# A change to a kernel

A Trainium2 kernel in Tile. Each change is traced through the code before it is run; then its result is given, and at the end why.

## The inputs

From the reference program:

~~~python
D_MODEL = 2048
BATCH = 1
SEQ = 512
DEPTH = 1
CHUNK = 64
N_META = 16
Q_BLOCK = 128
N_BRANCH = 2
BRANCH_WIDTH = D_MODEL // 2
HD_A = 128
H_A = BRANCH_WIDTH // HD_A
KV_A = H_A // 2
ROT_A = HD_A // 4
H_IDX = D_MODEL // 128
D_IDX = 64
ROT_IDX = D_IDX // 4
TOPK_MAX = 256
DK_B = 128
H_B = BRANCH_WIDTH // DK_B
DV_B = BRANCH_WIDTH // H_B
ROPE_THETA = 500000.0
EPS = 1e-6
SPLIT_SIZES = (H_A * HD_A, KV_A * HD_A, KV_A * HD_A, BRANCH_WIDTH,
               H_IDX * D_IDX, D_IDX, H_IDX,
               H_B * DK_B, H_B * DK_B, H_B * DV_B, BRANCH_WIDTH,
               N_BRANCH * D_MODEL)
N_IN = sum(SPLIT_SIZES)
kernel_name = "hybrid_dsa_hgrn2_gated_merge"
_drawn_inputs = setup_inputs
def setup_inputs(seed: int = 0) -> dict:
    key = jax.random.key(seed)
    ks = jax.random.split(key, 12)
    f32 = jnp.float32
    D = D_MODEL
    return {
        "x": jax.random.normal(ks[0], (BATCH, SEQ, D), f32),
        "meta_tokens": jax.random.normal(ks[1], (N_META, D), f32),
        "hgrn_lb_logits": 0.1 * jax.random.normal(ks[2], (DEPTH + 1, H_B * DK_B), f32),
        "norm_g": 1.0 + 0.02 * jax.random.normal(ks[3], (DEPTH, D), f32),
        "w_in": jax.random.normal(ks[4], (DEPTH, D, N_IN), f32) * D ** -0.5,
        "q_norm_g": 1.0 + 0.02 * jax.random.normal(ks[5], (DEPTH, HD_A), f32),
        "k_norm_g": 1.0 + 0.02 * jax.random.normal(ks[6], (DEPTH, HD_A), f32),
        "idx_k_norm_g": 1.0 + 0.02 * jax.random.normal(ks[7], (DEPTH, D_IDX), f32),
        "hgrn_out_norm_g": 1.0 + 0.02 * jax.random.normal(ks[8], (DEPTH, DV_B), f32),
        "w_branch": jax.random.normal(ks[9], (DEPTH, N_BRANCH, BRANCH_WIDTH, D), f32) * BRANCH_WIDTH ** -0.5,
        "w_out": jax.random.normal(ks[10], (DEPTH, D, D), f32) * D ** -0.5,
    }
def setup_inputs(seed=0):
    import zlib
    import numpy as np
    out = dict(_drawn_inputs(seed))
    spreads = {}
    factors = {'meta_tokens': 2.792,
     'hgrn_lb_logits': 8.0,
     'norm_g': 5.187,
     'q_norm_g': 8.0,
     'k_norm_g': 8.0,
     'idx_k_norm_g': 8.0,
     'hgrn_out_norm_g': 8.0}
    for name, (base, spread) in spreads.items():
        noise = np.random.default_rng([zlib.crc32(name.encode()), seed]).standard_normal(out[name].shape)
        drawn = base * np.exp(spread * noise) if base else spread * noise
        out[name] = __import__('jax').numpy.asarray(drawn.astype(out[name].dtype))
    for name, factor in factors.items():
        out[name] = (out[name] * factor).astype(out[name].dtype)
    return out
~~~

## The kernel

This version passes the check below. Parts that the changes do not touch are left out, as marked.

~~~python
from contextlib import ExitStack
import numpy as np
import concourse.bass as bass
import concourse.tile as tile
from concourse import mybir
from concourse._compat import with_exitstack
F32 = mybir.dt.float32
F32R = mybir.dt.float32r
BF16 = mybir.dt.bfloat16
U8 = mybir.dt.uint8
AF = mybir.ActivationFunctionType
OP = mybir.AluOpType
# ... lines 13 to 27 left out
WAIT = object()
# ... lines 29 to 33 left out
LAT = 180.0
# ... lines 35 to 39 left out
HA, HB, HC, HD = 0, 1, 2, 3
# ... lines 41 to 44 left out
class Core:
    def __init__(self, nc):
        self.nc = nc
        self.clk = {"pe": 0.0, "act": 0.0, "dve": 0.0, "pool": 0.0}
        self.wr = {}
        self.ac = {}
# ... lines 51 to 62 left out
        self.clk[eng] = e
# ... lines 64 to 88 left out
    def tr(self, out, in_, ident):
        self.nc.tensor.transpose(out, in_, ident)
        return self.at("pe", 107.0, [out], [in_])
    def act(self, out, in_, f, **kw):
        self.nc.scalar.activation(out, in_, f, **kw)
        outs = [out] + ([kw["accum_out"]] if "accum_out" in kw else [])
        ins = [in_] + [v for v in kw.values() if not isinstance(v, (int, float)) and v is not kw.get("accum_out")]
        c = 190 if "accum_out" in kw and self.more["act"] else 0
        return self.at("act", 60 + 0.833 * self.n(in_) + c, outs, ins)
    def tt(self, out, a, b, op):
        self.nc.vector.tensor_tensor(out, a, b, op=op)
        return self.at("dve", 65 + 1.042 * self.n(out), [out], [a, b])
# ... lines 101 to 127 left out
class Slots:
    def __init__(self, core, pool, tags, shape, space):
        self.core, self.pool, self.shape = core, pool, shape
        self.free = list(tags)
# ... lines 132 to 137 left out
    def get(self, name, dt=F32, home=None):
        assert self.free, "out of " + name
        now = self.core.clk["pe"]
        res = lambda x: int(x[1:]) % 4
        def key(x):
# ... lines 143 to 145 left out
            if home is None:
                return (wait, self.order.index(res(x)), self.last[x][0])
            return (wait + (0.0 if res(x) == home else 1500.0), self.last[x][0])
        t = min(self.free, key=key)
        self.free.remove(t)
        self.peak = max(self.peak, self.total - len(self.free))
        self.k += 1
        a = self.pool.tile(self.shape, dt, name=f"{name}_{self.k}", tag=t)
        nm = a.tensor.name
        self.tag[nm] = t
        self.core.ac[nm] = self.last[t]
        return a
    def put(self, *aps, late=0.0):
        for a in aps:
            nm = a.tensor.name
            t = self.tag.pop(nm)
# ... lines 162 to 167 stand in the diff
        for t in tags:
            self.last[t] = (self.core.clk["pe"], "pe")
@with_exitstack
def hybrid_kernel(ctx, tc, x, meta, vecs, w_in, rows, w_branch, w_out,
                  ident_d, tab_q, tab_a, tab_i, masks_d, out):
# ... lines 173 to 175 left out
    wp = ctx.enter_context(tc.tile_pool(name="weights", bufs=1))
    sp = ctx.enter_context(tc.tile_pool(name="slots", bufs=1))
    cp = ctx.enter_context(tc.tile_pool(name="consts", bufs=1))
    pp = ctx.enter_context(tc.tile_pool(name="psum", bufs=1, space=bass.MemoryType.PSUM))
    E = Core(nc)
    S = Slots(E, sp, [f"s{i}" for i in range(NSLOT)], [128, T], None)
    for i in range(NSLOT):
        sp.tile([128, T], F32, name=f"home{i}", tag=f"s{i}")
    B1 = Slots(E, pp, [f"b{i}" for i in range(6)], [128, 512], None)
    B2 = Slots(E, pp, ["c0"], [128, 2, 512], None)
    tasks, hold = [], []
    class Task:
        def __init__(self, gen, prio):
            self.gen, self.prio, self.t, self.done = gen, prio, 0.0, False
        def step(self):
# ... lines 191 to 196 left out
            if r is WAIT:
# ... lines 198 to 200 left out
    def spawn(gen, prio=1):
        t = Task(gen, prio)
        i = len(tasks)
        while i and tasks[i - 1].prio > prio:
            i -= 1
        tasks.insert(i, t)
        return t
    def pump(limit=3000.0):
        moved = True
        while moved:
            moved = False
            for t in list(tasks):
                now = E.clk["pe"]
                if t.prio > 5 and hold:
                    continue
                lim = limit if t.prio < 5 else 1200.0
                if t.t + MARGIN <= now and E.clk["dve"] < now + lim and E.clk["act"] < now + limit:
                    if not t.done and t.step():
                        moved = True
                        break
    def finish(t):
        while not t.done:
            pump(1e9)
# ... lines 224 to 228 left out
            else:
                assert any(u.step() for u in list(tasks)), "stuck"
    need = [2]
    def bank(name, ready=False):
        while len(B1.free) <= need[0] or ready and min(B1.last[t][0] for t in B1.free) > E.clk["pe"]:
            yield WAIT
        return B1.get(name)
    def pair(name, keep=0):
        while len(B2.free) <= keep:
            yield WAIT
        return B2.get(name)
    def ready():
        return sum(S.last[t][0] <= E.clk["pe"] for t in S.free)
    def slots(name, n=1, dt=F32, home=None):
        return [S.get(name, dt, home) for _ in range(n)]
    def slot(name, dt=F32, home=None):
        return S.get(name, dt, home)
    def lead(home, byte, turn=False):
        return (64 * home + byte + (DPO if turn else -DIST)) % 256 // 4
    X = {}
    blocks = [("m", NM, 0)] + [(b, 128, NM + 128 * b) for b in range(4)]
    def load_x(b, q):
        X[b] = slots("x", 4)
# ... lines 252 to 264 left out
    for c in range(2):
        s = wp.tile([128, 1088], F32, name=f"xm{c}", tag=f"wh{c}")[:, :1024]
        nc.sync.dma_start(s[:NM, :], meta[:, 1024 * c:1024 * c + 1024])
# ... lines 268 to 285 stand in the diff
        yield E.clk["pe"] + 3000.0
        for li, m in enumerate(LEVELS):
# ... lines 288 to 295 left out
    class Job:
        def __init__(self, kind, c0, nc_, meta=False, mv=None, kts=KT, done=None, req=None, n=0, pre=None):
            self.kind, self.c0, self.ncols, self.meta, self.kts = kind, c0, nc_, meta, kts
            self.done, self.req, self.n, self.pre = done, req, n, pre
# ... lines 300 to 302 left out
            for k0 in range(0, kts, step):
                ch = {"job": self, "k0": k0, "nk": step, "c0": c0, "ncols": nc_, "i": len(stream)}
                stream.append(ch)
                self.chunks.append(ch)
                ch["prep"] = len(preps_)
                preps_.append(ch)
    class Pair:
        def __init__(self, kind, c0, c1, k0, k1, nk, ncols, n=0, w=256, f=AF.Copy, done=None):
            self.kind, self.c0, self.n, self.done, self.nk, self.ncols = kind, c0, n, done, nk, ncols
            self.w, self.f = w, f
            self.meta, self.pre, self.req = False, None, None
            self.raw = {}
            for nm, c, k in (("11", c0, k0), ("21", c1, k0), ("22", c1, k1), ("12", c0, k1)):
                ch = self.raw[nm] = {"job": self, "k0": k, "nk": nk, "c0": c, "ncols": ncols, "i": len(stream)}
                stream.append(ch)
            self.ops = []
            for nm in ("11", "s2", "12", "s3", "s1", "22", "s4"):
                op = {"pair": self, "name": nm, "prep": len(preps_)}
                preps_.append(op)
                self.ops.append(op)
# ... lines 323 to 326 left out
    def load_chunk(ch):
        j, i = ch["job"], ch["i"]
# ... lines 329 to 394 left out
    def sum_1(pr):
        if not hasattr(pr, "s1"):
            load_upto(pr.raw["22"]["i"])
            pr.s1 = wp.tile([128, 1024], F32, name=f"sum1_{pr.raw['11']['i']}", tag="s1")
            E.tt(pr.s1, pr.raw["21"]["raw"], pr.raw["22"]["raw"], OP.add)
    def sum_2(pr):
        if not hasattr(pr, "s2"):
            pr.s2 = wp.tile([128, 1024], F32, name=f"sum2_{pr.raw['11']['i']}", tag="s2")
            E.tt(pr.s2, pr.s1, pr.raw["11"]["raw"], OP.add)
    def sum_3(pr):
        if not hasattr(pr, "s3"):
            pr.s3 = pr.raw["21"]["raw"]
            E.dma_add(pr.s3, pr.raw["11"]["raw"])
    def sum_4(pr):
        if not hasattr(pr, "s4"):
            pr.s4 = pr.raw["12"]["raw"]
            E.dma_add(pr.s4, pr.s2)
    def prep_op(k, op):
        pr, nm = op["pair"], op["name"]
        first = pr.raw["11"]["i"]
        load_upto(first + (0 if nm == "11" else 2 if nm == "s2" else 3))
        raw = {c: ch["raw"] for c, ch in pr.raw.items() if "raw" in ch}
        if nm in raw:
            src = raw[nm]
        else:
            for f in (sum_1, sum_2, sum_3, sum_4)[:int(nm[1]) if nm != "s1" else 1]:
                f(pr)
            src = {"s1": pr.s1, "s2": pr.s2, "s3": raw["21"], "s4": raw["12"]}[nm]
        home, half = HOME[nm]
        if pr.kind == "out":
            h, l = hi_lo(k, src, 1024, lead(0, MRES[MOP[nm]], True))
        else:
            h, l = hi_lo(k, src, 1024, lead(home, 1056 * half + 4 * (264 - pr.w)), 0 * (nm == "22"))
        w = pr.ncols
        op["h"], op["l"] = cut([h], w), cut(l, w)
        used = {"s3": 2, "22": 3, "s4": 4}.get(nm)
# ... lines 431 to 436 left out
    def turn_done():
        turned[0] -= 1
# ... lines 439 to 445 stand in the diff
        E.tt(lbt[:, :, 2], l1, lbt[:, :, 0], OP.subtract)
        yield E.act(lbt[:, :, 1:3], lbt[:, :, 1:3], AF.Exp)
# ... lines 448 to 453 left out
        turns["slots"] = slots("turns", 2)
        for n, o, nb, t in (("q", 64, 4, turns["slots"][0]), ("k", 128, 5, turns["slots"][1])):
            t = turns[n] = t[:, :64 * nb].rearrange("p (b d) -> p b d", b=nb)
# ... lines 457 to 463 stand in the diff
        p = NM if b == "m" else 128
        for c in range(4):
            xs, ac = X[b][c][:p, :512], st[b][:p, c:c + 1]
            if c % 2:
                E.dve([junk[c % 2], st[b]], [xs], 512, lambda v: v.scalar_tensor_tensor(
                    junk[c % 2][:p, :512], xs, 1.0, xs, op0=OP.mult, op1=OP.mult, accum_out=ac))
            else:
                E.act(junk[c % 2][:p, :512], xs, AF.Square, accum_out=ac)
# ... lines 472 to 481 left out
    hH, hL = [], []
# ... lines 483 to 487 left out
    def prep(half, kt):
        if half == 0:
            hH.append(slot("hH", F32R, (HA, HB)[kt // 8]))
            hL.append(slot("hL", F32R, (HA, HB)[kt // 8]))
        bs = ((("m", 0, 1)), (2, 3))[half]
        pb = B1.get("px")
        n = (272, 256)[half]
        for b in bs:
            p = NM if b == "m" else 128
            if b == "m":
                o = bass.AP(pb.tensor, pb.offset, [list(pb.ap[0]), [264, 2], [1, 8]])
            else:
                o = pb[:, 128 * (b % 2) + 8 - 8 * half:128 * (b % 2) + 136 - 8 * half]
            E.tr(o, X[b][kt // 4][:p, 128 * (kt % 4):128 * (kt % 4) + 128], ident[:p, :p])
        c = slice(272 * half, 272 * half + n)
        g = cvec[:, kt:kt + 1]
        E.act(hH[kt][:, c], pb[:, :n], AF.Copy, scale=g)
        E.stt(hL[kt][:, c], pb[:, :n], g, hH[kt][:, c].bitcast(F32), OP.mult, OP.subtract)
        B1.put(pb)
        if kt % 4 == 3:
            S.put(*[X[b][kt // 4] for b in bs if b != "m"])
    def norm_rope(ps, p, ntab, tab, name):
# ... lines 510 to 519 left out
        E.tt(yv, ps, r[:, 8:12, None].to_broadcast([p, 4, 128]), OP.mult)
# ... lines 521 to 529 left out
    CQ, SQ = cp.tile([128, 672], F32, name="CQ", tag="bias"), slot("sq")
    def ki_task(kw):
        pb = yield from pair("pki")
        E.tr(pb[:16, 1, :80], kw[:80, 0:16], ident[:80, :80])
        for b in range(4):
            e = E.tr(pb[:, 0, 80 * b:80 * b + 80], kw[:80, 16 + 128 * b:144 + 128 * b], ident[:80, :80])
# ... lines 536 to 547 left out
        r = sq[:, 320:340]
        E.red(r[:, 0:5], s)
        E.ts(r[:, 5:10], r[:, 0:5], 1.0 / 64, EPS, OP.mult, OP.add)
# ... lines 551 to 557 stand in the diff
        E.tt(t[:, :, 0:8], y[:, :, 8:16], tabI[:, :, 16:24], OP.mult)
        E.tt(t[:, :, 8:16], y[:, :, 0:8], tabI[:, :, 24:32], OP.mult)
        E.tt(y[:, :, 0:16], a, t, OP.add)
# ... lines 561 to 569 left out
        pb = yield from pair("pki")
        E.tr(pb[:, 0, 0:16], dm[:16, :128], ident[:16, :16])
        for b in range(4):
            e = E.tr(pb[:, b // 2, 16 + 128 * b:144 + 128 * b] if b < 2 else
# ... lines 574 to 576 left out
        for c0, n, v in ((0, 272, pb[:, 0, :272]), (272, 256, pb[:, 1, :256])):
            E.act(kkH[:, c0:c0 + n], v, AF.Copy)
            E.tt(kkL[:, c0:c0 + n], v, kkH[:, c0:c0 + n].bitcast(F32), OP.subtract)
        S.put(d, dm)
        B2.put(pb)
# ... lines 582 to 602 stand in the diff
        kkH, kkL = kk
        if not score:
            a, b, c = slots("score", 3)
            score.extend((a[:, 0:144], a[:, 144:416], b, c))
        for i in range(2):
            hd = 2 * j + i
            while len(B1.free) < need[0] + 2 or not B2.free or B2.last["c0"][0] > E.clk["pe"] or \
                    sorted(B1.last[t][0] for t in B1.free)[1] > E.clk["pe"]:
                yield WAIT
            p01, p2, p3 = B1.get("psc"), B1.get("psc"), B2.get("psc")
# ... lines 613 to 618 left out
                    E.mm(v, lq, kkH[:, c], True, False)
                    e = E.mm(v, lq, kkL[:, c], False, True)
            yield e
# ... lines 622 to 627 stand in the diff
                for qt, o in qts:
                    kq = KQ[qt]
                    sc, rv, w = score[qt][:, :kq], r[:, o:o + kq], wi[:, qt, hd:hd + 1]
                    if hd == 0:
                        e = E.ts(sc, rv, w, None, OP.mult)
                    else:
                        e = E.stt(sc, rv, w, sc, OP.mult, OP.add)
# ... lines 635 to 640 stand in the diff
            first_bias()
            for qt in range(4):
                topk_tasks.append(spawn(topk_task(qt), 6))
# ... lines 644 to 648 left out
    def first_bias():
        t = cp.tile([128, 1344], BF16, name="bias", tag="bias")
        E.ac[t.tensor.name] = E.ac[CQ.tensor.name]
        for k in KQ:
            o = sum(b.shape[1] for b in bias)
            bias.append(t[:, o:o + k])
    def topk_task(qt):
        while qt > 1 and not topk_tasks[qt - 2].done:
            yield WAIT
# ... lines 658 to 674 left out
        first_two.append(qt)
# ... lines 676 to 696 left out
        for I in range(4):
# ... lines 698 to 703 left out
    def room(n, keep=4):
        while len(S.free) < n + keep:
            yield WAIT
# ... lines 707 to 710 left out
        S.put(tile, late=9000.0)
# ... lines 712 to 715 left out
        S.put(tb, late=9000.0)
        stored.add(key)
    def back_T(y, p, pbv):
        for b in range(4):
            e = E.tr(pbv[:, p * b:p * b + p], y[:p, 128 * b:128 * b + 128], ident[:p, :p])
        return e
    def split_T(dst, dl, src, gcol, n):
        sc = gq1[:, gcol:gcol + 1]
        E.act(dst[:, :n], src[:, :n], AF.Copy, scale=sc)
        return E.stt(dl[:, :n], src[:, :n], sc, dst[:, :n].bitcast(F32), OP.mult, OP.subtract)
    def tokens(src, x, d, tab, name):
        yield from room(1)
# ... lines 728 to 732 left out
        S.put(tb, late=9000.0)
        yield E.clk["pe"] + 8000.0
        yield from room(3)
# ... lines 736 to 742 stand in the diff
            E.act(sq[:, 128 * c:128 * c + 128].rearrange("p (I i) -> p I i", I=4), inner(y, 4, c), AF.Square,
                  accum_out=r[:, c:c + 1])
# ... lines 745 to 749 left out
        E.tt(yv, yv, r[:, None, 8:12, None].to_broadcast([128, 4, 4, 32]), OP.mult)
# ... lines 751 to 760 left out
        yield e
        return y
# ... lines 763 to 769 stand in the diff
        spawn(fan_out(kd_[g][:, 16:528], tb, e, ("k", g)), 0)
        if g < 3:
            turn_done()
        else:
            yield from room(3)
            pb = yield from bank("pkm")
            for i in range(4):
                e = E.tr(pb[:16, 128 * i:128 * i + 128], KM[:, 16 * i:16 * i + 16], ident)
            yield e
            y, e = yield from norm_rope(pb[:16].rearrange("p (b d) -> p b d", b=4), 16, 4,
                                        turns["k"][:16, 4:5, :].to_broadcast([16, 4, 64]), "km")
            B1.put(pb)
# ... lines 782 to 784 left out
            pb = yield from bank("pkm")
# ... lines 786 to 790 left out
            B1.put(pb)
            spawn(keep_out([(kd_[i][:, 0:16], m[:, 16 * i:16 * i + 16]) for i in range(4)], m, e, "km"), 0)
    def va_task(g, xv):
        yield from room(1)
# ... lines 795 to 797 left out
        spawn(fan_out(vd_[g], tb, e, ("v", g)), 0)
        if g == 3:
            yield E.clk["pe"] + 4000.0
            yield from room(2)
            pm = yield from bank("pvm")
            for i in range(4):
                e = E.tr(pm[:16, 128 * i:128 * i + 128], VX[:, 16 * i:16 * i + 16], ident)
            yield e
            a, b = slots("vm", 2, F32R)
            E.act(a[:16, :512], pm[:16], AF.Copy)
            e = E.tt(b[:16, :512], pm[:16], a[:16, :512].bitcast(F32), OP.subtract)
            B1.put(pm)
# ... lines 810 to 814 left out
    def vs_task():
        while len(stored) < 18:
            yield WAIT
        yield from room(9)
        vx3.extend((slot("vS", F32R), slot("pS", F32R), slot("pS", F32R), slot("v3")))
# ... lines 820 to 824 left out
    zad = [tc.dram_tile([128, 512], F32, name=f"zad{h}") for h in range(8)]
    yd = [tc.dram_tile([128, 512], F32, name=f"yd{h}") for h in range(8)]
    def spill(dst, s, e, key=None):
        yield e
        nc.sync.dma_start(dst, s[:, :512])
        S.put(s, late=9000.0)
        if key:
            y_out.add(key)
    y_out, kept = set(), {}
    small = [cp.tile([128, 16], F32, name=f"small{i}") for i in range(2)]
# ... lines 835 to 841 stand in the diff
        spawn(fan_out(qd_[h], tb, e, ("q", h)), 0)
        turn_done()
# ... lines 844 to 855 left out
    def att_task(h):
        g = h // 2
        while not vx3 or h and h - 1 not in got or not topk_done():
            yield WAIT
        if h:
            yield from room(7 if h % 2 == 0 else 3, 6)
            fetch(h)
            yield E.clk["pe"] + 10000.0
        else:
            yield from room(6, 6)
# ... lines 866 to 874 left out
        while h and att.get(h - 1, 0) < 2 or len(S.free) < 8:
            yield WAIT
        sm = small[h % 2]
        ps, pbs, vs = {}, {}, {}
        for qt in (3, 2, 1, 0):
            kq = KQ[qt]
            sl = slice(128 * qt, 128 * qt + 128)
            if kq > 512:
                pb = yield from pair("plg")
                parts = [(pb[:, c, :264], slice(264 * c, 264 * c + 264)) for c in range(2)]
                vs[qt] = pb[:, :, :264]
            else:
                if qt:
                    pb = yield from bank("plg", True)
# ... lines 889 to 1011 left out
    zd = [tc.dram_tile([128, 512], F32, name=f"zd{h}") for h in range(8)]
# ... lines 1013 to 1017 left out
    def hgrn_task(h, prev):
        while prev and not prev.done:
            yield WAIT
        while not all(i in hg[h] for i in ("q", "k")):
# ... lines 1022 to 1028 left out
        at = AT[0]
# ... lines 1030 to 1056 left out
        def update(li, k, qa, kn, qn):
            m = LEVELS[li]
            lo = 0 if m < 16 else 16
# ... lines 1060 to 1150 left out
        sq, on = slot("hsq"), slot("on")
# ... lines 1152 to 1168 left out
    def vt_task(h, vx):
# ... lines 1170 to 1175 left out
        S.put(vb, late=9000.0)
        yield E.clk["pe"] + 7000.0
        while not S.free:
            yield WAIT
        hg[h]["vt"] = slot("vt")
        nc.sync.dma_start(hg[h]["vt"][:, :512], fd[2 * h + 1])
    def gate_task(h, on, z):
        while ready() < 2:
            yield WAIT
# ... lines 1185 to 1188 left out
        S.put(ob, late=9000.0)
        yield E.clk["pe"] + 7000.0
        while not S.free:
            yield WAIT
        on = slot("ot")
# ... lines 1194 to 1197 left out
        if h < 6:
            spawn(spill(yd[h], z, e, ('y', h)), 0)
# ... lines 1200 to 1203 left out
    def silu_mul(b, name):
        s = slot(name)
        E.act(s[:, :512], b, AF.Sigmoid)
        E.tt(s[:, :512], b, s[:, :512], OP.mult)
        B1.put(b)
        return s
    def copy_pair(b, name):
# ... lines 1211 to 1214 left out
        B1.put(*b)
        return s
    def d_kiwi(b):
# ... lines 1218 to 1221 left out
        E.act(s[:80, 272:528], b[:80, 1, :256], AF.Copy)
        B2.put(b)
# ... lines 1224 to 1238 stand in the diff
        return t.rearrange("p (a b) -> p a b", a=2)
    def d_ka(g):
        def f(x):
            E.act(meta8(KM[:, 16 * g:16 * g + 16]), halves(x)[:, :, 0:8], AF.Copy)
            spawn(ka_task(g, x), 1)
        return f
    def d_va(g):
        def f(x):
            E.act(meta8(VX[:, 16 * g:16 * g + 16]), halves(x)[:, :, 0:8], AF.Copy)
            spawn(va_task(g, x), 1)
        return f
    def d_qa(h):
        return lambda x: spawn(q_task(h, x), 1)
    def silu(g, name):
        s = main_slot(name)
        E.act(s[:, :512], g[:, :512], AF.Sigmoid)
        e = E.tt(s[:, :512], g[:, :512], s[:, :512], OP.mult)
        S.put(g)
        return s, e
    def d_qb(h):
        def f(g):
            if not hg.setdefault("lb", 0):
                hg["lb"] = 1
                spawn(lb_task(), 1)
            hg.setdefault(h, {})["q"] = silu(g, "hq")[0]
        return f
    def d_fb(h):
        def f(g):
# ... lines 1267 to 1274 left out
            if h == 0:
                assert {"km", "vm"} <= stored
                AT.append(slot("attn"))
                E.pool([MT], [], 128, lambda v: v.memset(MT, 0.0))
                E.pool([AT[0]], [], T // 2, lambda v: v.memset(AT[0], 0.0))
            hg_tasks.append(spawn(hgrn_task(h, hg_tasks[-1] if hg_tasks else None), 1))
        return f
    def d_ib(h):
        def f(g):
            E.act(VM[h % 2].rearrange("p (a b) -> p a b", a=2), halves(g)[:, :, 0:8], AF.Copy)
            spawn(vt_task(h, g), 1)
# ... lines 1286 to 1341 stand in the diff
        while not S.free:
            pump(1e9)
            if not S.free:
                E.clk["pe"] += 200
                assert E.clk["pe"] < 4e6, "no slot for " + name
        return slot(name)
    def run_pair(pr, nxt, late, last):
        w = pr.w
        bk, W, V = {}, slice(0, w), slice(w, 2 * w)
        for i, (wn, tn, bn, on_) in enumerate(SEVEN):
            op = pr.ops[i]
            split_upto(op["prep"] + 2)
            if not on_:
# ... lines 1355 to 1362 stand in the diff
                E.mm(b, op["h"][k], tl, False, False, loose=True)
                E.mm(b, op["l"][k], th, False, k == 7, loose=True)
                pump(1500.0 if i in (0, 1, 4) and k > 2 else 3000.0)
            if i == 0:
                p1 = main_slot("p1")
            elif i == 1:
                E.tt(p1[:, V], p1[:, W], b, OP.subtract)
            elif i == 3:
                E.tt(p1[:, W], b, p1[:, W], OP.subtract)
                B1.put(bk["y"])
            elif i == 4:
                g2 = main_slot("g2")
                E.tt(g2[:, V], p1[:, W], b, OP.subtract)
            elif i == 5:
                E.tt(g2[:, W], p1[:, W], b, OP.add)
                B1.put(bk["w"])
            elif i == 6:
                E.tt(g1[:, V], p1[:, V], b, OP.add)
                B1.put(bk["z"])
                S.put(p1)
            if i == 1:
                sum_4(pr)
# ... lines 1385 to 1389 left out
            if late:
                late.pop(0)()
            if i == 2:
                g1 = main_slot("g1")
                E.act(g1[:, W], b, pr.f)
                B1.put(bk["x"])
            elif i == 5:
                late.append(lambda g=g2: pr.done[1](g))
            elif i == 6:
                late.append(lambda g=g1: pr.done[0](g))
            if pr is pairs[-2] and i == 2:
                fetch(0, 0)
            if last:
                if i == 2:
                    fetch(0, 1)
                    first_y.extend(load_y(4, 6, nc.gpsimd))
                elif i == 3:
                    S.put(*hH[:8], *hL[:8])
                    for h in range(8):
                        yH[1, h], yL[1, h] = slots("yH", 2, F32R, YHOME[1])
# ... lines 1410 to 1416 left out
                    S.put(*[t for k in range(8) for t in TB[k]["tiles"][:2]])
                elif i == 5:
                    S.put(*[TB[k]["tiles"][2] for k in range(8)])
# ... lines 1420 to 1438 left out
    def run_out(pr, nxt):
        c, r, al = pr.c0, pr.n, slice(0, 512)
# ... lines 1441 to 1449 left out
        for i, (wn, tn, _, _) in enumerate(SEVEN):
# ... lines 1451 to 1538 left out
    def m_task(k):
        while len(S.free) < 7 + (k > 3) or k > 5 and not od.get("go"):
            yield WAIT
        r1, r2 = merged[k], merged[k + 8]
        lo, hi, al = slice(0, 256), slice(256, 512), slice(0, 512)
        t, u = slots("mt", 2)
        E.tt(t[:, lo], r1[:, lo], r1[:, hi], OP.subtract)
        E.tt(r1[:, hi], r1[:, hi], r2[:, hi], OP.subtract)
        yield E.tt(t[:, hi], t[:, lo], r2[:, hi], OP.add)
        e = E.tt(u[:, lo], r2[:, lo], t[:, hi], OP.subtract)
        yield e
        o = {}
        for nm, src in (("a", r1), ("b", r2), ("c", t)):
            h, l = o[nm] = [at_byte(t, MRES[nm]) for t in slots("mh", 2, F32R, (2,) if nm == "c" else (0, 1))]
            E.act(h[:, al], src[:, al], AF.Copy)
            e = E.tt(l[:, al], src[:, al], h[:, al].bitcast(F32), OP.subtract)
# ... lines 1555 to 1557 left out
        E.act(h[:, lo], u[:, lo], AF.Copy)
        e = E.tt(h[:, hi], u[:, lo], h[:, lo].bitcast(F32), OP.subtract)
        S.put(u)
        (ah, al_), (bh, bl), (ch, cl) = o["a"], o["b"], o["c"]
        TM[k] = {"11": (ah[:, lo], al_[:, lo]), "t3": (ah[:, hi], al_[:, hi]),
                 "21": (bh[:, lo], bl[:, lo]), "22": (bh[:, hi], bl[:, hi]),
                 "t1": (ch[:, lo], cl[:, lo]), "t2": (ch[:, hi], cl[:, hi]), "t4": (h[:, lo], h[:, hi])}
        yield e
    m_tasks = []
    def d_br(n, j):
        def f(b):
# ... lines 1569 to 1572 left out
            else:
# ... lines 1574 to 1577 left out
                if j > 7:
                    m_tasks.append(spawn(m_task(j - 8), 5 if j > 13 else 3))
            B1.put(b)
# ... lines 1581 to 1583 left out
    def d_gate(n, j, c0):
        def f(g):
            E.act(g[:, c0:512], g[:, c0:512], AF.Sigmoid)
            nc.sync.dma_start(gd[n][j], g[:, :512])
            S.put(g, late=9000.0)
# ... lines 1589 to 1595 stand in the diff
                load_gates(n, p + 1)
            elif n == 1:
                load_gates(0, 0)
        return f
# ... lines 1600 to 1607 stand in the diff
                   ((C_QB, d_qb), (C_ZB, d_zp), (C_ZA, d_za), (C_QA, d_qa)))
    gates = [(n, j) for n in (1, 0) for j in range(0, 16, 2)]
    def gate_pair():
        n, j = gates.pop(0)
# ... lines 1612 to 1615 left out
    for h in range(0, 8, 2):
        two(A[h], A[h + 1])
        if h == 4:
            jobs[-1].pre = lambda: spawn(consts(), 2)
    for g in range(4):
        two((C_KA + 128 * g, d_ka(g)), (C_VA + 128 * g, d_va(g)), w=264)
        if g == 2:
            jobs[-1].pre = lambda: spawn(make_masks(), 2)
# ... lines 1624 to 1626 left out
    for h in range(8):
# ... lines 1628 to 1630 left out
        if h == 0:
            jobs[-1].pre = lambda: E.more.update(act=130.0, dve=85.0)
        for _ in range((1,1,1,2,1,2,1,2)[h]):
            gate_pair()
    while gates:
        gate_pair()
    jobs[-1].pre = lambda: (first_y.extend(load_y(0, 4, nc.gpsimd)), spawn(vs_task(), 1),
                            [spawn(att_task(h), 1) for h in range(8)])
    pairs = [j for j in jobs if j.kind == "pair"]
    for n in (1, 0):
        for p in range(8):
            for i in range(2):
                j = p + 8 * i
                jobs.append(Job("br", 128 * j, 128, kts=8, n=n, done=d_br(n, j), req=None if i else req_br(n, p)))
    jobs[-1].pre = lambda: [f(jobs[ji]) for f in (sum_1, sum_2, sum_3)]
    for c in range(4):
        jobs += [Pair("out", 512 * c, 512 * c + 256, 4 * r, 8 + 4 * r, 4, 256, n=r) for r in range(2)]
# ... lines 1648 to 1651 left out
    def mm3(o, ch, kk, kt, mh, ml, a, z):
# ... lines 1653 to 1672 left out
        for _ in range(n):
# ... lines 1674 to 1690 left out
        for kt in range(KT):
# ... lines 1692 to 1710 left out
        E.clk[k] = max(E.clk[k], E.clk["pe"]) + (2500.0 if k in ("dve", "act") else 0.0)
    npair, late, ahead = 0, [], []
    first_out = min(i for i, j in enumerate(jobs) if j.kind == "out")
    for ji, job in enumerate(jobs[2:], 3):
# ... lines 1715 to 1726 left out
        if job.kind == "out":
            if ji - 1 == first_out:
                OB.extend(B1.get("po") for _ in range(6))
                OB.append(B2.get("po")[:, 0])
                load_xq(0)
            nxt = jobs[ji] if ji < len(jobs) else None
            run_out(job, nxt)
            continue
        while len(B1.free) < 1 + job.meta:
            pump(1e9)
            if len(B1.free) < 1 + job.meta:
                E.clk["pe"] += 200
        if job.meta:
            b = [B1.get("pg"), B1.get("pg")]
            parts = [(b[c][:, :264], slice(264 * c, 264 * c + 264)) for c in range(2)]
        else:
            b = B1.get("pg")
            parts = [(b[:job.ncols, :], slice(0, 512))]
            if job.kind == "in":
                parts = [(b[:job.ncols, :].rearrange("p (a b) -> p a b", a=2), None)]
        if job.kind == "br" and job.n == 0 and job.c0 in (0, 1024):
            ahead.append((job, b))
# ... lines 1749 to 1751 left out
            for kt in range(8):
                while (0, kt) not in yL or not pv_tasks[kt].done:
                    pump(1e9)
                    if (0, kt) not in yL or not pv_tasks[kt].done:
                        E.clk["pe"] += 200
                for j, o in ahead:
                    mm6(o, j.chunks[0], kt, yH[0, kt], yL[0, kt], kt == 0, kt == 7)
                    pump()
# ... lines 1760 to 1762 left out
        for ch in job.chunks:
            split_upto(ch["prep"] + 2)
            for kk_ in range(ch["nk"]):
                kt = ch["k0"] + kk_
                if job.kind == "in":
                    mh, ml = hH[kt], hL[kt]
                else:
                    mh, ml = yH[job.n, kt], yL[job.n, kt]
                if job.kind == "br":
                    mm6(b, ch, kk_, mh, ml, kt == 0, kt == 7)
                    pump()
                    continue
# ... lines 1775 to 1780 stand in the diff
        "ident", "tab_q", "tab_a", "tab_i", "masks"]
_OUTS = [((1, 512, 2048), "float32")]
# ... lines 1783 to 1787 left out
def _tok(a):
    r = np.zeros((128, 5, a.shape[1]), np.float32)
# ... lines 1790 to 1792 left out
def _shape_consts():
    ca, sa = _rope(32)
    ci, si = _rope(16)
    tab_a = _tok(np.concatenate([ca, ca, -sa, sa], 1))
# ... lines 1797 to 1802 left out
    for m in LEVELS:
# ... lines 1804 to 1806 left out
        parts.append(mk)
    masks = np.concatenate(parts, 1).astype(np.float32)
    return {"ident": np.eye(128, dtype=np.float32), "tab_q": np.ascontiguousarray(tab_q),
            "tab_a": tab_a, "tab_i": tab_i, "masks": masks}
def kernel(**inputs):
    import concourse.bacc as _bacc
    import concourse.tile as _tile
    from concourse.bass_utils import run_bass_kernel_spmd as _run
# ... lines 1815 to 1818 left out
    data = {
# ... lines 1820 to 1823 left out
        "rows": c(np.concatenate([i["idx_k_norm_g"][0], qg[:32], swap(qg), kg[:32], swap(kg)])[None]),
# ... lines 1825 to 1828 left out
    for name in _INS:
        a = data[name]
        arrays[f"in_{name}_dram"] = a
        args.append(nc.dram_tensor(f"in_{name}_dram", a.shape, mybir.dt.from_np(a.dtype), kind="ExternalInput").ap())
    for k, (shape, dtype) in enumerate(_OUTS):
        dt = mybir.dt.from_np(np.dtype(dtype))
        args.append(nc.dram_tensor(f"out_{k}_dram", shape, dt, kind="ExternalOutput").ap())
# ... lines 1836 to 1839 left out
~~~

## The check

Each version is built for the chip and then run in the instruction-level simulator with its race detector on. The run must end, and the outputs must be finite and agree with the reference within bounds. A version can fail by a data race, a semaphore race, a deadlock, NaN or inf, wrong values, a read of memory that it has not written, or a refusal by the build. The simulator fills memory that was never written with NaN and refuses most reads of bytes that still belong to an earlier tile. Tile gives a tile its slot at its first write; tiles of one tag take their slots in the order in which the code first writes them, while other ready work may be reordered; a deadlock over slots is found when the kernel is built.

## Change 1, to the kernel above

~~~diff
--- before.py
+++ after.py
@@ -162,6 +162,14 @@
             w = self.core.ac.get(nm, (0.0, "pe"))
             self.last[t] = (max(w[0], self.core.clk["pe"]) + late, "dma") if late else w
             self.free.append(t)
+    def again(self, a, name, dt):
+        nm = a.tensor.name
+        t = self.tag.pop(nm)
+        self.k += 1
+        b = self.pool.tile(self.shape, dt, name=f"{name}_{self.k}", tag=t)
+        self.tag[b.tensor.name] = t
+        self.core.ac[b.tensor.name] = self.core.ac[nm]
+        return b
     def add(self, tags):
         self.free += tags
         self.total += len(tags)
@@ -268,18 +276,14 @@
         X["m"] += [s[:, 0:512], s[:, 512:1024]]
     load_x(1, nc.sync)
     MT = cp.tile([128, 256], F32, name="MT")
-    tabs = slots("tabs", 1)
-    tabA = tabs[0][:, 0:320].rearrange("p (b d) -> p b d", b=5)
-    RB = tabs[0][:, 320:512]
     tabI = MT[:, 0:160].rearrange("p (b d) -> p b d", b=5)
     wi = MT[:, 160:224].rearrange("p (b d) -> p b d", b=4)
     masks = cp.tile([128, 256], U8, name="masks")
     def load_consts():
-        nc.sync.dma_start(RB, rows.to_broadcast([128, 192]))
+        nc.sync.dma_start(CQ[:, 512:576], rows[:, 0:64].to_broadcast([128, 64]))
         nc.sync.dma_start(tabI, tab_i)
         nc.sync.dma_start(CQ[:, :512], tab_q[:, :512])
         nc.sync.dma_start(SQ[:, :512], tab_q[:, 512:])
-        nc.sync.dma_start(tabA, tab_a)
     def make_masks():
         mf = slot("mf")
         nc.sync.dma_start(mf[:, :448], masks_d)
@@ -439,7 +443,14 @@
         if not turned[0]:
             S.put(*turns["slots"])
     def consts():
-        yield E.clk["pe"] + 3000.0
+        while not S.free:
+            yield WAIT
+        tabs = slot("tabs")
+        tabA = tabs[:, 0:320].rearrange("p (b d) -> p b d", b=5)
+        RB = tabs[:, 320:512]
+        nc.sync.dma_start(RB, rows.to_broadcast([128, 192]))
+        nc.sync.dma_start(tabA, tab_a)
+        yield E.clk["pe"] + 6000.0
         l0, l1 = cvec[:, 16:24], cvec[:, 24:32]
         E.tt(lbt[:, :, 0], l0, l1, OP.max)
         E.tt(lbt[:, :, 1], l0, lbt[:, :, 0], OP.subtract)
@@ -457,7 +468,7 @@
             E.tt(t[:, :, 0:32], tabA[:, :nb, 0:32], RB[:, None, o:o + 32].to_broadcast([128, nb, 32]), OP.mult)
             E.tt(t[:, :, 32:64], tabA[:, :nb, 32:64], RB[:, None, o + 32:o + 64].to_broadcast([128, nb, 32]),
                  OP.mult)
-        S.put(tabs[0])
+        S.put(tabs)
     st = {b: fp.tile([128, 8], F32, name=f"st{b}") for b, _, _ in blocks}
     junk = slots("junk", 2)
     def norm_x(b):
@@ -551,7 +562,7 @@
         e = E.ptt(r[:, 10:15], r[:, 5:10], mhalf[:, 0:5], OP.pow)
         yield e
         E.tt(y, y, r[:, 10:15, None].to_broadcast([128, 5, 64]), OP.mult)
-        E.tt(y, y, RB[:, None, 0:64].to_broadcast([128, 5, 64]), OP.mult)
+        E.tt(y, y, CQ[:, None, 512:576].to_broadcast([128, 5, 64]), OP.mult)
         a = sq[:, 0:80].rearrange("p (b d) -> p b d", b=5)
         t = sq[:, 80:160].rearrange("p (b d) -> p b d", b=5)
         E.tt(a, y[:, :, 0:16], tabI[:, :, 0:16], OP.mult)
@@ -582,21 +593,28 @@
         kk.extend((kkH, kkL))
     score = []
     idx_left = [8]
+    idx_on = [0, 0]
     def idx_task(j, xq):
-        a, b = slot("qpx"), slot("qxc")
+        while not S.free or idx_on[0] < j:
+            yield WAIT
+        a, b = slot("qpx"), xq
         n = 512
         mask = [(i + 8 if i < 8 else (i - 8 if i < 16 else i)) for i in range(32)]
         E.dve([a], [xq], n, lambda v: v.stream_shuffle(a[:, :n], xq[:, :n], mask))
         E.tt(b[:, :n], xq[:, :n], CQ[:, :n], OP.mult)
         E.tt(a[:, :n], a[:, :n], SQ[:, :n], OP.mult)
         e = E.tt(b[:, :n], a[:, :n], b[:, :n], OP.add)
-        S.put(a, xq)
-        yield e
+        S.put(a)
+        yield e
+        while len(S.free) < (2 if not idx_on[1] else 7):
+            yield WAIT
         st_ = slots("qst", 2, F32R)
+        idx_on[1] += 1
         for i, (hi, lo) in enumerate(((slice(0, 64), slice(64, 128)), (slice(64, 128), slice(0, 64)))):
             E.act(st_[i][hi, :n], b[hi, :n], AF.Copy)
             e = E.tt(st_[i][lo, :n], b[hi, :n], st_[i][hi, :n].bitcast(F32), OP.subtract)
         S.put(b)
+        idx_on[0] += 1
         yield e
         while not kk:
             yield WAIT
@@ -622,6 +640,8 @@
             for n, p, pool, v, qts in ((416, p01, B1, p01[:, :416], ((0, 0), (1, 144))),
                                        (400, p2, B1, p2[:, :400], ((2, 0),)),
                                        (528, p3, B2, p3[:, :, :264], ((3, 0),))):
+                while not S.free:
+                    yield WAIT
                 r = slot("rl")
                 E.act(r[:, :n].rearrange("p (a b) -> p a b", a=2) if n == 528 else r[:, :n], v, AF.Relu)
                 pool.put(p)
@@ -635,6 +655,7 @@
                 S.put(r)
                 yield E.clk["pe"]
         S.put(*st_)
+        idx_on[1] -= 1
         idx_left[0] -= 1
         if not idx_left[0]:
             S.put(kkH, kkL, SQ)
@@ -736,7 +757,7 @@
         y = slot(name + "y")
         nc.sync.dma_start(y[:, :512], d)
         yield E.clk["pe"] + 9000.0
-        yield from room(1, 3)
+        yield from room(1, 2)
         sq = slot(name + "s")
         r = y[:, 512:528]
         for c in range(4):
@@ -763,7 +784,7 @@
     def ka_task(g, xk):
         y = yield from tokens({(0, 256): xk[:, 8:264], (2, 256): xk[:, 272:528]}, xk, kd_[g][:, 16:528],
                               "k", "ka")
-        yield from room(1)
+        yield from room(1, 2)
         tb = slot("kT")
         e = turn(tb, {(0, 512): y[:, :512]}, 4, True)
         S.put(y)
@@ -835,7 +856,7 @@
     SC = 128.0 ** -0.5
     def q_task(h, xq):
         y = yield from tokens({(0, 512): xq[:, :512]}, xq, qd_[h], "q", "qa")
-        yield from room(1)
+        yield from room(1, 2)
         tb = slot("qT")
         e = turn(tb, {(0, 512): y[:, :512]}, 4, True)
         S.put(y)
@@ -1224,15 +1245,14 @@
         spawn(ki_task(s), 0)
     def d_qi(j):
         def f(b):
-            s = slot("xqi")
+            s = main_slot("xqi")
             E.act(s[:, :512], b, AF.Copy)
             B1.put(b)
             spawn(idx_task(j, s), 1)
         return f
     def d_za(h):
         def f(g):
-            s, e = silu(g, "zs")
-            spawn(spill(zad[h], s, e), 0)
+            spawn(spill(zad[h], g, E.act(g[:, :512], g[:, :512], AF.Silu)), 0)
         return f
     hg_tasks = []
     def meta8(t):
@@ -1286,56 +1306,63 @@
         return f
     def d_zb(h):
         def f(b):
-            s = silu_mul(b, "hz")
+            s = slot("hz")
+            E.act(s[:, :512], b, AF.Silu)
+            B1.put(b)
             hg.setdefault(h, {})["z"] = 1
-            spawn(spill(zd[h], s, E.clk["dve"] + LAT), 0)
+            spawn(spill(zd[h], s, E.clk["act"] + LAT), 0)
         return f
     def d_zp(h):
         def f(g):
-            s, e = silu(g, "hz")
             hg.setdefault(h, {})["z"] = 1
-            spawn(spill(zd[h], s, e), 0)
+            spawn(spill(zd[h], g, E.act(g[:, :512], g[:, :512], AF.Silu)), 0)
         return f
-    TB = {}
+    TB, placed = {}, []
     def tops_task(i):
         lo, hi, al = slice(0, 264), slice(264, 528), slice(0, 528)
         for k in range(4 * i, 4 * i + 4):
-            while len(S.free) < (min(10, 6 + idx_left[0]) if idx_left[0] else 6) or k > 3 and k - 4 not in TB:
+            while len(S.free) < 4 or k > 3 and k - 4 not in TB:
                 yield WAIT
-            if k % 2 == 0:
-                t3 = slot("t3")
-            r1, r2, t1 = slots("tr", 3)
-            c = r2
-            d = t3[:, 264 * (k % 2):264 * (k % 2) + 264]
-            E.tt(r1[:, al], hH[k][:, al].bitcast(F32), hL[k][:, al].bitcast(F32), OP.add)
-            yield E.tt(r2[:, al], hH[8 + k][:, al].bitcast(F32), hL[8 + k][:, al].bitcast(F32), OP.add)
-            E.tt(t1[:, lo], r1[:, lo], r1[:, hi], OP.subtract)
-            E.tt(t1[:, hi], t1[:, lo], r2[:, hi], OP.add)
-            E.tt(d, r1[:, hi], r2[:, hi], OP.subtract)
-            e = E.tt(c[:, lo], r2[:, lo], t1[:, hi], OP.subtract)
-            S.put(r1)
+            u, v, t = slots("tr", 3)
+            E.tt(u[:, al], hH[k][:, al].bitcast(F32), hL[k][:, al].bitcast(F32), OP.add)
+            yield E.tt(v[:, al], hH[8 + k][:, al].bitcast(F32), hL[8 + k][:, al].bitcast(F32), OP.add)
+            E.tt(t[:, lo], u[:, lo], u[:, hi], OP.subtract)
+            E.tt(t[:, hi], t[:, lo], v[:, hi], OP.add)
+            E.tt(v[:, hi], u[:, hi], v[:, hi], OP.subtract)
+            e = E.tt(v[:, lo], v[:, lo], t[:, hi], OP.subtract)
+            S.put(u)
             yield e
-            a, b, t4 = slots("tT", 2, F32R, HC) + [slot("tT", F32R, HD)]
-            E.act(a[:, al], t1[:, al], AF.Copy)
-            E.act(t4[:, lo], c[:, lo], AF.Copy)
-            E.tt(b[:, al], t1[:, al], a[:, al].bitcast(F32), OP.subtract)
-            e = E.tt(t4[:, hi], c[:, lo], t4[:, lo].bitcast(F32), OP.subtract)
-            S.put(t1, c)
+            while len(S.free) < 2:
+                yield WAIT
+            a, b = slots("tT", 2, F32R, HC)
+            E.act(a[:, al], t[:, al], AF.Copy)
+            e = E.tt(b[:, al], t[:, al], a[:, al].bitcast(F32), OP.subtract)
+            S.put(t)
             TB[k] = {"11": (hH[k][:, lo], hL[k][:, lo]), "t3": (hH[k][:, hi], hL[k][:, hi]),
                      "21": (hH[8 + k][:, lo], hL[8 + k][:, lo]), "22": (hH[8 + k][:, hi], hL[8 + k][:, hi]),
-                     "t1": (a[:, lo], b[:, lo]), "t2": (a[:, hi], b[:, hi]), "t4": (t4[:, lo], t4[:, hi]),
-                     "tiles": (a, b, t4), "t3f": d, "t3s": t3}
+                     "t1": (a[:, lo], b[:, lo]), "t2": (a[:, hi], b[:, hi]),
+                     "tiles": [a, b], "v": v}
             yield e
     def place_t3(k):
         while k not in TB:
             pump(1e9)
             if k not in TB:
                 E.clk["pe"] += 200
-        h, l = TB[k]["t3"]
-        E.act(h, TB[k]["t3f"], AF.Copy)
-        E.tt(l, TB[k]["t3f"], h.bitcast(F32), OP.subtract)
-        if k % 2:
-            S.put(TB[k]["t3s"])
+        (h, l), d = TB[k]["t3"], TB[k]["v"][:, 264:528]
+        E.act(h, d, AF.Copy)
+        E.tt(l, d, h.bitcast(F32), OP.subtract)
+        placed.append(k)
+    def place_t4(k):
+        while not S.free:
+            pump(1e9)
+            if not S.free:
+                E.clk["pe"] += 200
+        t, c = slot("tT", F32R, HD), TB[k]["v"]
+        E.act(t[:, 0:264], c[:, 0:264], AF.Copy)
+        E.tt(t[:, 264:528], c[:, 0:264], t[:, 0:264].bitcast(F32), OP.subtract)
+        S.put(c)
+        TB[k]["t4"] = (t[:, 0:264], t[:, 264:528])
+        TB[k]["tiles"].append(t)
     SEVEN = (("11", "11", "x", 0), ("s2", "t2", "y", 0), ("12", "21", "x", 1), ("s3", "t3", "y", 1),
              ("s1", "t1", "z", 0), ("22", "t4", "w", 0), ("s4", "22", "z", 1))
     def main_slot(name):
@@ -1355,8 +1382,10 @@
                 bk[bn] = B1.get("p" + bn)
             b = bk[bn][:, W]
             for k in range(8):
-                if pr is pairs[0] and i == 1:
+                if pr is pairs[0] and i == 1 and k not in placed:
                     place_t3(k)
+                if pr is pairs[0] and i == 3:
+                    place_t4(k)
                 th, tl = (t[:, 264 - w:264] for t in (TB[k][tn] if i else (hH[k], hL[k])))
                 st_ = k == 0 and not on_
                 E.mm(b, op["h"][k], th, st_, False, loose=True)
@@ -1589,7 +1618,7 @@
         return f
     t_task, first_y = [], []
     def pre_t():
-        t_task.extend(spawn(tops_task(i), 2) for i in range(2))
+        t_task.extend(spawn(tops_task(i), 1) for i in range(2))
     def req_br(n, p):
         def f():
             if p < 7:
@@ -1600,8 +1629,9 @@
     jobs = [Job("in", C_KI, 80, True, done=d_kiwi)]
     jobs += [Job("in", C_QI + 128 * j, 128, done=d_qi(j)) for j in range(8)]
     jobs += [Job("in", C_ZB + 128 * h, 128, done=d_zb(h)) for h in range(NZ)]
-    jobs[3].pre = pre_t
+    jobs[2].pre = pre_t
     jobs[-1].pre = lambda: (sum_1(jobs[ji]), sum_2(jobs[ji]), hold.append(1))
+    plain = list(jobs)
     def two(a, b, **kw):
         jobs.append(Pair("pair", a[0], b[0], 0, 8, 8, 128, done=(a[1], b[1]), **kw))
     Q, Z, A, QA = ([(c + 128 * h, d(h)) for h in range(8)] for c, d in
@@ -1775,6 +1805,8 @@
                 for o, c in parts:
                     u, v = (t[:, c] if c else halves(t)[:, :, 8:264] for t in (mh, ml))
                     mm3(o, ch, kk_, kt, u, v, kt == 0, kt == job.kts - 1)
+                if job is plain[-1] and kt > 7 and kt - 8 in TB:
+                    place_t3(kt - 8)
                 pump()
         job.done(b)
 _INS = ["x", "meta", "vecs", "w_in", "rows", "w_branch", "w_out",
~~~

### Trace

1. Hunks in order.
- `Slots.again`: new method, same tag under a new tile name.
- Constants: the `tabs` slot leaves the set-up. The index-norm row goes to `CQ[:, 512:576]`, and `tabA`/`RB` move into `consts()`.
- `consts()`: waits for a slot, loads two tables, yields 6000, ends with `S.put(tabs)`.
- `ki_task`: reads `CQ[:, None, 512:576]`.
- `idx_task`: `b = xq` in place, counters `idx_on`, guards on `S.free`.
- `tokens`, `ka_task`, `q_task`: `room` keeps 2 slots.
- `d_qi`: `main_slot`. `d_za`, `d_zb`, `d_zp`: one Silu.
- `tops_task`: tiles u, v, t, and no t4. `place_t3` reads `v`; `place_t4` is new; both are called in `run_pair` or in the last plain job.
- `pre_t`: priority 1, attached to `jobs[2]`.

2. `again`: no printed line calls it, so it emits nothing.

3. Does CQ have room, and who writes the new columns? CQ is [128, 672] F32. Columns 0:512 come from `tab_q[:, :512]` and 512:576 from `rows[:, 0:64].to_broadcast([128, 64])`. `rows` is 64 + 32 + 32 + 32 + 32 = 192 wide, and its first 64 are `idx_k_norm_g`, the same values as the old `RB[:, 0:64]`. The read at `CQ[:, None, 512:576]` broadcasts to [128, 5, 64], which fits y.

4. When does the tag "bias" change hands? The bias tile of 1344 BF16 is 2688 bytes, equal to 672 × 4. `first_bias()` stands after the `idx_left[0]` test reaches zero. All eight tasks have traced their CQ reads by then, and each passed `while not kk`, so `ki_task` had traced its norm read. Tracing order puts every CQ access before the first bias write.

5. `tabs` in `consts()`: both DMAs write columns 0:320 and 320:512, which cover `tab_a` (5 × 64) and `rows` (192). The products for "q" read RB at 64 and "k" at 128, each 64 wide and ending at 192 at most. These follow the DMAs in the code, so the tracked dependency, rather than the 6000 estimate, makes them wait. `S.put(tabs)` follows the last read. `RB` and `tabA` are now local. The printed outside use was in `ki_task` and has been changed; left-out lines are not judged.

6. Could `turns["k"]` be missing when `ka_task` reads it? `consts` is spawned by a pre at h == 4 of the A pairs. The first key pair comes after the pairs h == 4 and 6, and `ka_task` needs another 8000 and 9000 on the clock. `consts` waits for one slot plus 6000. The order is likely; slot counts cannot be formed because NSLOT is left out.

7. `idx_task`, in-place work. The shuffle reads xq into a; then `E.tt(b, xq, CQ)` overwrites xq in place. Is the shuffle's input still whole? The shuffle is traced first and both are on VectorE, with the WAR tracked. a*SQ and a+b follow. Equal start and step make the in-place tensor op safe. `S.put(a)` comes after a's last read, and b goes back after both splits. xq itself is never put separately, so there is no double put.

8. Can `idx_on` lock the tasks? Task 0: `idx_on[0] < 0` is false. It takes a, returns it, needs 2 free, takes st_, returns b and sets `idx_on[0]` to 1. Task 1 may then start; a middle task j = 4 starts at count 4, and task 7 at count 7. The increment precedes `while not kk`, so later tasks do not need scoring to finish in order to pass the first gate. A second holder of st_ needs 7 free; otherwise it waits until `idx_on[1]` falls to 0 after `S.put(*st_)`, then needs 2. The active holder needs one slot for "rl", now guarded. No cycle appears in these gates alone.

9. `slots("score", 3)` is unguarded. Task 0 may have seen only 2 free, taken both and returned one. If nothing else is freed before `kk` arrives, `assert self.free` would fire. Meanwhile ki's temporaries come back, but `tops_task` takes three when four are free. The start count is left out, so the question stays open as the main build risk. `main_slot` in `d_qi` does guard its own request.

10. Silu: `E.act(g[:, :512], g[:, :512], AF.Silu)` is in place on ScalarE, in SBUF. The Trainium skill's ScalarE page lists Silu among the functions, and the compiler places the table load. Value x·sigmoid(x) equals the removed pair. `spill` yields, issues the DMA of the same columns, then puts g; the DMA waits on the traced write. In `d_zb` the PSUM bank is put after its only read, and the spill time now comes from the ACT clock, which is only an estimate.

11. `tops_task` algebra, k = 0. u = r1, v = r2. t lo = u lo − u hi; t hi = t lo + v hi, read before v hi is overwritten; v hi = u hi − v hi, the old `d`; v lo = v lo − t hi, the old c lo. u is put after its last read. Tile a/b split t as before. v stays live in TB.

12. Does `place_t3` overwrite hH hi too early? In the last plain job at kt = 8 it writes `hH[0][:, 264:528]`. That job's matmul for kt = 0 is already traced, and kt = 8..15 read hH[8..15]. At kt = 15 it writes hH[7]. `kt - 8 in TB` ensures u has read hH. The pair's i == 0 reads `hH[k][:, 264 - w:264]`, columns 8:264, untouched. t3 is first used at i == 3. Missing k are placed at i == 1 because of `k not in placed`, so none is done twice, which would matter once v was released.

13. `place_t4`: at i == 3 for k = 0..7, t4 is written in full, 0:264 and 264:528, before i == 5 reads it as ("22", "t4"). It reads v lo and then `S.put(c)`; `place_t3` for every k ended by i == 1, so v hi has no later reader. `tiles.append(t)` gives index 2, which is released at i == 5; `tiles[:2]` remain a and b. Later pairs find t4 in TB, because only `pairs[0]` places it.

14. `pre_t` one job earlier: the main loop starts at `jobs[2]`, after the first two jobs that build hH and hL. Where pre is called is left out. If it runs at the loop head, every hH tile exists with both halves; the task reads columns 0:528, which halves 0:272 and 272:528 fill.

15. MT: `wi` is read until the last index task, and `d_fb(0)` later memsets MT. Slower index tasks could be overtaken. Between them lie the A and key/value pairs and `{"km", "vm"} <= stored`, many microseconds of matmul. No printed line enforces it, though the gap is large.

16. Smaller `room` keeps: `tokens` takes one after seeing three free, `ka_task` likewise, so their own requests cannot assert.

17. Weighing: the data paths close, and Tile orders all reuse of slots. The open items are slot exhaustion at "score" and a late index task against MT. The riskiest new access is the early overwrite of hH hi, closed by `kt > 7 and kt - 8 in TB`. The forecast is a pass, with build refusal as the next likely outcome.

Verdict before the run: it passes the check (chance of passing: 70 in 100).

### Result

The version passed the check.

## Why change 1 passed

A near version deadlocked:

~~~text
DeadlockException: Deadlock detected!
Tile tT_83_1018 (needed by I-1020, InstActivation from kernel.py::93) is waiting for a slot of tag 's66' of pool 'slots' (bufs=1); all of that tag's slots are held by tr_74_928.
Tile raw15_1035 (needed by I-1036, InstDMACopy from kernel.py::338) is waiting for a slot of tag 'raw3' of pool 'weights' (bufs=1); all of that tag's slots are held by raw9_500.
If the tiles on a line above must be live at the same time, raise bufs= for their tag or give some of them another tag.
  line 1860, in kernel: with _tile.TileContext(nc) as tc:
~~~

From that version to this one:

~~~diff
--- before.py
+++ after.py
@@ -1324,22 +1324,23 @@
             while len(S.free) < 4 or k > 3 and k - 4 not in TB:
                 yield WAIT
-            t, u = slots("tr", 2, F32, HC)
-            v = slot("tr", F32, HD)
+            u, v, t = slots("tr", 3)
             E.tt(u[:, al], hH[k][:, al].bitcast(F32), hL[k][:, al].bitcast(F32), OP.add)
             yield E.tt(v[:, al], hH[8 + k][:, al].bitcast(F32), hL[8 + k][:, al].bitcast(F32), OP.add)
-            E.tt(u[:, lo], u[:, lo], u[:, hi], OP.subtract)
-            E.tt(t[:, hi], u[:, lo], v[:, hi], OP.add)
-            E.tt(v[:, lo], v[:, lo], t[:, hi], OP.subtract)
-            yield E.tt(v[:, hi], u[:, hi], v[:, hi], OP.subtract)
-            a, b = S.again(t, "tT", F32R), S.again(u, "tT", F32R)
-            E.act(a[:, lo], u[:, lo], AF.Copy)
-            E.act(b[:, hi], t[:, hi], AF.Copy)
-            E.tt(b[:, lo], u[:, lo], a[:, lo].bitcast(F32), OP.subtract)
-            e = E.tt(a[:, hi], t[:, hi], b[:, hi].bitcast(F32), OP.subtract)
-            t4 = S.again(v, "tT", F32R)
+            E.tt(t[:, lo], u[:, lo], u[:, hi], OP.subtract)
+            E.tt(t[:, hi], t[:, lo], v[:, hi], OP.add)
+            E.tt(v[:, hi], u[:, hi], v[:, hi], OP.subtract)
+            e = E.tt(v[:, lo], v[:, lo], t[:, hi], OP.subtract)
+            S.put(u)
+            yield e
+            while len(S.free) < 2:
+                yield WAIT
+            a, b = slots("tT", 2, F32R, HC)
+            E.act(a[:, al], t[:, al], AF.Copy)
+            e = E.tt(b[:, al], t[:, al], a[:, al].bitcast(F32), OP.subtract)
+            S.put(t)
             TB[k] = {"11": (hH[k][:, lo], hL[k][:, lo]), "t3": (hH[k][:, hi], hL[k][:, hi]),
                      "21": (hH[8 + k][:, lo], hL[8 + k][:, lo]), "22": (hH[8 + k][:, hi], hL[8 + k][:, hi]),
-                     "t1": (a[:, lo], b[:, lo]), "t2": (b[:, hi], a[:, hi]), "t4": (t4[:, hi], t4[:, lo]),
-                     "tiles": (a, b, t4), "v": v}
+                     "t1": (a[:, lo], b[:, lo]), "t2": (a[:, hi], b[:, hi]),
+                     "tiles": [a, b], "v": v}
             yield e
     def place_t3(k):
@@ -1353,7 +1354,14 @@
         placed.append(k)
     def place_t4(k):
-        (p, q), c = TB[k]["t4"], TB[k]["v"][:, 0:264]
-        E.act(p, c, AF.Copy)
-        E.tt(q, c, p.bitcast(F32), OP.subtract)
+        while not S.free:
+            pump(1e9)
+            if not S.free:
+                E.clk["pe"] += 200
+        t, c = slot("tT", F32R, HD), TB[k]["v"]
+        E.act(t[:, 0:264], c[:, 0:264], AF.Copy)
+        E.tt(t[:, 264:528], c[:, 0:264], t[:, 0:264].bitcast(F32), OP.subtract)
+        S.put(c)
+        TB[k]["t4"] = (t[:, 0:264], t[:, 264:528])
+        TB[k]["tiles"].append(t)
     SEVEN = (("11", "11", "x", 0), ("s2", "t2", "y", 0), ("12", "21", "x", 1), ("s3", "t3", "y", 1),
              ("s1", "t1", "z", 0), ("22", "t4", "w", 0), ("s4", "22", "z", 1))
~~~

`tops_task` could most easily have broken where the rounded tiles take slots. Here `a, b = slots("tT", 2, F32R, HC)` draws them from free tags while `t` is still held. `S.put(t)` follows the last reads of `t`, so no reader of an old tile waits for that tile's own slot.

The near version instead wrote `a, b = S.again(t, "tT", F32R), S.again(u, "tT", F32R)`, which puts `a` on the tag of `t` and `b` on the tag of `u`. `E.act(a[:, lo], u[:, lo], AF.Copy)` then needs `t` released. `t` is still to be read by `E.act(b[:, hi], t[:, hi], AF.Copy)`, which needs `u` released, and `u` is read by the first activation itself: a cycle.

The message shows `tT_83_1018` needed by activation I-1020, with the tag held by `tr_74_928`. The names do not say which pair, but `a` on `t` is likely, since tile 1018, a second tile and then I-1020 fit the code's order. The `raw15_1035` line is likely a consequence.

The near `place_t4` has a second cycle: `p` lies on the tag of `v`, which the same activation reads. Here `slot("tT", F32R, HD)` comes before `S.put(c)`.

The deciding rule is a slot given at first write, which the check's description states, and held until the old tile's accesses finish; the message shows only that `tr_74_928` still held it.

On a chip. No chip run of this version is shown, and a pass in the simulator leaves that open.

The trace in hindsight. The forecast was right. Steps 11 and 13 decided it: `u` is put after its last read, `v` stays live, and `place_t4` reads `v` before `S.put(c)`. Neither asked whether a new tile's tag is still held by a tile that its first writer reads, or one of whose readers it must precede, which is the near version's fault. Step 2 rightly found `again` uncalled. Step 8 overstates one point: `idx_on[0] += 1` comes after the second gate, so with fewer than seven slots free task 1 waits there for task 0's scoring, and task 2 waits with it at the first gate. That wait is not a cycle, so the step's conclusion stands. Step 1 is loose: the last plain job calls only `place_t3`, and `place_t4` is called only in `run_pair`.

Recounted: 1344 × 2 = 672 × 4 = 2688 bytes; 64 + 4 × 32 = 192; 264 − 256 = 8.

The pass settles, for this build and simulator, step 9's doubt about `slots("score", 3)` and step 15's about `MT`. Steps 6, 9 and 14 rested on left-out lines (NSLOT, where `pre` is called), and step 15 on an estimated gap. The passing version has no fault at either place in the run.

To carry over. When a change puts a new tile on a `bufs=1` tag of a tile that is still to be read, check that the new tile's first writer neither reads the old tile nor must precede one of its readers. Two tiles that exchange slots, each filled from the other, form such a cycle.
